# Expert-output combine moved to the tensor engine with diagonal weight matrices, and new hand-shaking for the block store in the expert loop

A Trainium2 kernel in raw Bass, reviewed for correctness before it was run.

## The reference

~~~python
import math
import jax
import jax.numpy as jnp
from jax import lax
import numpy as np
D_MODEL = 1024
BATCH = 1
SEQ = 128
DEPTH = 1
DEC_BATCH = 1
DEC_SEQ = 512
PAST_LEN = 128
GRID_W = 64
RMS_EPS = 1e-6
S5_WIDTH = D_MODEL // 2
S5_GROUP = 16
S5_GROUPS = S5_WIDTH // S5_GROUP
S5_STATE = 64
HG_HEADS = 4
HG_DK = 128
HG_DV = (D_MODEL // 2) // HG_HEADS
HG_WIDTH = HG_HEADS * HG_DV
HG_KW = HG_HEADS * HG_DK
HG_CHUNK = 64
N_EXPERTS = 16
N_GROUPS = 4
EXPERTS_PER_GROUP = N_EXPERTS // N_GROUPS
TOP_K = 2
D_FF = D_MODEL
MOE_BLOCK = 128
IN_COLS = S5_WIDTH + 3 * HG_KW + 2 * HG_WIDTH + 2 * D_MODEL
IN_SPLITS = (S5_WIDTH, S5_WIDTH + HG_KW, S5_WIDTH + 2 * HG_KW, S5_WIDTH + 3 * HG_KW,
             S5_WIDTH + 3 * HG_KW + HG_WIDTH, S5_WIDTH + 3 * HG_KW + 2 * HG_WIDTH,
             S5_WIDTH + 3 * HG_KW + 2 * HG_WIDTH + D_MODEL)
kernel_name = 'hybrid_s5_hgrn2_moe_diffusion_step'
def rmsnorm(x, w):
    xf = x.astype(jnp.float32)
    y = xf * lax.rsqrt(jnp.mean(xf * xf, axis=-1, keepdims=True) + RMS_EPS)
    return y.astype(x.dtype) * w
def adaln(cvec, w_ada, b_ada):
    m = jax.nn.silu(cvec) @ w_ada + b_ada
    return jnp.split(m[:, None, :], 6, axis=-1)
def grid_pos_embed(rows, dtype):
    f32 = jnp.float32
    r = jnp.repeat(jnp.arange(rows, dtype=f32), GRID_W)
    col = jnp.tile(jnp.arange(GRID_W, dtype=f32), rows)
    quarter = D_MODEL // 4
    omega = 1.0 / (10000.0 ** (jnp.arange(quarter, dtype=f32) / quarter))
    def axis_embed(p):
        ang = p[:, None] * omega[None, :]
        return jnp.concatenate([jnp.sin(ang), jnp.cos(ang)], axis=-1)
    return jnp.concatenate([axis_embed(r), axis_embed(col)], axis=-1).astype(dtype)
def s5_scan(bu, lam_bar):
    a = jnp.broadcast_to(lam_bar, bu.shape)
    def combine(e1, e2):
        a1, b1 = e1
        a2, b2 = e2
        return a1 * a2, a2 * b1 + b2
    return lax.associative_scan(combine, (a, bu), axis=1)[1]
def s5_mixer(u, h0, lam_re, lam_im, log_step, b_re, b_im, c_re, c_im, s5_d, w_glu, b_glu):
    f32 = jnp.float32
    bsz, L, _ = u.shape
    uf = u.astype(f32).reshape(bsz, L, S5_GROUPS, S5_GROUP)
    uc = uf.astype(jnp.complex64)
    b_c = lax.complex(b_re.astype(f32), b_im.astype(f32))
    c_c = lax.complex(c_re.astype(f32), c_im.astype(f32))
    total = None
    finals = []
    for d in range(2):
        lam = lax.complex(jnp.minimum(lam_re[d].astype(f32), -1e-4), lam_im[d].astype(f32))
        step = jnp.exp(log_step[d].astype(f32))[:, None]
        lam_bar = jnp.exp(lam * step)
        b_bar = ((lam_bar - 1.0) / lam)[:, :, None] * b_c
        ud = uc if d == 0 else uc[:, ::-1]
        bu = jnp.einsum('blgc,gpc->blgp', ud, b_bar)
        if h0 is not None:
            bu = bu.at[:, 0].add(lam_bar * h0[:, d])
        st = s5_scan(bu, lam_bar)
        finals.append(st[:, -1])
        st = st if d == 0 else st[:, ::-1]
        total = st if total is None else total + st
    y = jnp.einsum('gcp,blgp->blgc', c_c, total).real + s5_d.astype(f32) * uf
    g = jax.nn.gelu(y.reshape(bsz, L, S5_WIDTH))
    out = g * jax.nn.sigmoid(g @ w_glu.astype(f32) + b_glu.astype(f32))
    return out.astype(u.dtype), jnp.stack(finals, axis=1)
def gla_chunked(q, k, v, logf, h0):
    bsz, L, H, _ = q.shape
    dv = v.shape[-1]
    n = L // HG_CHUNK
    def chunks(t):
        return t.reshape(bsz, n, HG_CHUNK, H, t.shape[-1]).transpose(1, 0, 3, 2, 4)
    tri = jnp.tril(jnp.ones((HG_CHUNK, HG_CHUNK), dtype=bool))[:, :, None]
    def step(S, blk):
        qb, kb, vb, gb = blk
        bcum = jnp.cumsum(gb, axis=2)
        rel = bcum[:, :, :, None, :] - bcum[:, :, None, :, :]
        decay = jnp.exp(jnp.where(tri, rel, -jnp.inf))
        att = jnp.einsum('bhtd,bhsd,bhtsd->bhts', qb, kb, decay)
        o = jnp.einsum('bhts,bhsv->bhtv', att, vb) + jnp.einsum('bhtd,bhdv->bhtv', qb * jnp.exp(bcum), S)
        btot = bcum[:, :, -1:]
        S = S * jnp.exp(btot[:, :, 0])[..., None] + jnp.einsum('bhsd,bhsv->bhdv', kb * jnp.exp(btot - bcum), vb)
        return S, o
    S, o = lax.scan(step, h0, (chunks(q), chunks(k), chunks(v), chunks(logf)))
    return o.transpose(1, 0, 3, 2, 4).reshape(bsz, L, H, dv), S
def hgrn2_mixer(q_in, f_fwd, f_bwd, i_in, g_out, h0, lb, norm_w):
    f32 = jnp.float32
    bsz, L, _ = q_in.shape
    q = jax.nn.silu(q_in.astype(f32).reshape(bsz, L, HG_HEADS, HG_DK)) * (HG_DK ** -0.5)
    v = i_in.astype(f32).reshape(bsz, L, HG_HEADS, HG_DV)
    total = None
    finals = []
    for d, f_raw in enumerate((f_fwd, f_bwd)):
        f = lb[d] + (1.0 - lb[d]) * jax.nn.sigmoid(f_raw.astype(f32))
        f = f.reshape(bsz, L, HG_HEADS, HG_DK)
        k, logf = 1.0 - f, jnp.log(f)
        args = (q, k, v, logf) if d == 0 else (q[:, ::-1], k[:, ::-1], v[:, ::-1], logf[:, ::-1])
        s0 = jnp.zeros((bsz, HG_HEADS, HG_DK, HG_DV), f32) if h0 is None else h0[:, d]
        o, S = gla_chunked(*args, s0)
        finals.append(S)
        o = o if d == 0 else o[:, ::-1]
        total = o if total is None else total + o
    o = total * lax.rsqrt(jnp.mean(total * total, axis=-1, keepdims=True) + RMS_EPS)
    o = o.reshape(bsz, L, HG_WIDTH) * norm_w.astype(f32) * jax.nn.silu(g_out.astype(f32))
    return o.astype(q_in.dtype), jnp.stack(finals, axis=1)
def moe_ffn(x, router_w, router_b, w_gate, w_up, w_down):
    f32 = jnp.float32
    n_tok, dm = x.shape
    scores = jax.nn.sigmoid(x.astype(f32) @ router_w.astype(f32))
    sel = (scores + router_b.astype(f32)).reshape(n_tok, N_GROUPS, EXPERTS_PER_GROUP)
    group_score = lax.top_k(sel, 2)[0].sum(-1)
    best = jnp.argmax(group_score, axis=-1)
    in_group = jnp.take_along_axis(sel, best[:, None, None], axis=1)[:, 0]
    _, local = lax.top_k(in_group, TOP_K)
    expert = best[:, None] * EXPERTS_PER_GROUP + local
    wts = jnp.take_along_axis(scores, expert, axis=1)
    wts = wts / jnp.sum(wts, axis=-1, keepdims=True)
    n_slots = n_tok * TOP_K
    flat_e = expert.reshape(-1)
    order = jnp.argsort(flat_e)
    e_sorted = flat_e[order]
    counts = jnp.zeros((N_EXPERTS,), jnp.int32).at[flat_e].add(1)
    padded = (counts + MOE_BLOCK - 1) // MOE_BLOCK * MOE_BLOCK
    pad_end = jnp.cumsum(padded)
    pad_start = pad_end - padded
    raw_start = jnp.cumsum(counts) - counts
    dest = pad_start[e_sorted] + jnp.arange(n_slots, dtype=jnp.int32) - raw_start[e_sorted]
    n_blocks = -(-n_slots // MOE_BLOCK) + N_EXPERTS
    tok = order // TOP_K
    xb = jnp.zeros((n_blocks * MOE_BLOCK, dm), x.dtype).at[dest].set(x[tok])
    blk_expert = jnp.minimum(
        jnp.searchsorted(pad_end, jnp.arange(n_blocks, dtype=jnp.int32) * MOE_BLOCK, side='right'),
        N_EXPERTS - 1)
    def expert_block(args):
        xe, e = args
        return (jax.nn.silu(xe @ w_gate[e]) * (xe @ w_up[e])) @ w_down[e]
    yb = lax.map(expert_block, (xb.reshape(n_blocks, MOE_BLOCK, dm), blk_expert)).reshape(-1, dm)
    y_slot = yb[dest] * wts.reshape(-1)[order][:, None].astype(x.dtype)
    return jax.ops.segment_sum(y_slot, tok, num_segments=n_tok)
def trunk_layer(x, cvec, s5_h0, hg_h0, lb, w_ada, b_ada, norm1_w, norm2_w, w_in,
                lam_re, lam_im, log_step, b_re, b_im, c_re, c_im, s5_d, w_glu, b_glu,
                hg_norm_w, w_br_s5, w_br_hg, w_out, router_w, router_b, w_gate, w_up, w_down):
    shift1, scale1, gate1, shift2, scale2, gate2 = adaln(cvec, w_ada, b_ada)
    h = rmsnorm(x, norm1_w) * (1.0 + scale1) + shift1
    u, q_in, f_fwd, f_bwd, i_in, g_out, gate_s5, gate_hg = jnp.split(h @ w_in, IN_SPLITS, axis=-1)
    y_s5, s5_fin = s5_mixer(u, s5_h0, lam_re, lam_im, log_step, b_re, b_im, c_re, c_im, s5_d, w_glu, b_glu)
    y_hg, hg_fin = hgrn2_mixer(q_in, f_fwd, f_bwd, i_in, g_out, hg_h0, lb, hg_norm_w)
    merged = jax.nn.sigmoid(gate_s5) * (y_s5 @ w_br_s5) + jax.nn.sigmoid(gate_hg) * (y_hg @ w_br_hg)
    x = x + gate1 * (merged @ w_out)
    h = rmsnorm(x, norm2_w) * (1.0 + scale2) + shift2
    bsz, L, _ = x.shape
    ffn = moe_ffn(h.reshape(bsz * L, D_MODEL), router_w, router_b, w_gate, w_up, w_down)
    x = x + gate2 * ffn.reshape(bsz, L, D_MODEL)
    return x, s5_fin, hg_fin
def setup_inputs(seed: int = 0) -> dict:
    key = jax.random.key(seed)
    ks = iter(jax.random.split(key, 40))
    f32 = jnp.float32
    def nrm(shape, scale):
        return scale * jax.random.normal(next(ks), shape, f32)
    G, P = S5_GROUPS, S5_STATE
    n_idx = jnp.arange(P, dtype=f32)
    return {
        'x_prompt': nrm((BATCH, SEQ, D_MODEL), 1.0),
        'x_sample': nrm((DEC_BATCH, DEC_SEQ, D_MODEL), 1.0),
        'state_s5_re': nrm((DEC_BATCH, DEPTH, 2, G, P), 0.3),
        'state_s5_im': nrm((DEC_BATCH, DEPTH, 2, G, P), 0.3),
        'state_hg': nrm((DEC_BATCH, DEPTH, 2, HG_HEADS, HG_DK, HG_DV), 0.3),
        'c': nrm((DEC_BATCH, D_MODEL), 1.0),
        'c_ctx': nrm((D_MODEL,), 1.0),
        'w_ada': nrm((DEPTH, D_MODEL, 6 * D_MODEL), 0.5 * D_MODEL ** -0.5),
        'b_ada': nrm((DEPTH, 6 * D_MODEL), 0.01),
        'norm1_w': 1.0 + nrm((DEPTH, D_MODEL), 0.01),
        'norm2_w': 1.0 + nrm((DEPTH, D_MODEL), 0.01),
        'w_in': nrm((DEPTH, D_MODEL, IN_COLS), D_MODEL ** -0.5),
        's5_lam_re': -0.5 + nrm((DEPTH, 2, G, P), 0.01),
        's5_lam_im': math.pi * n_idx + nrm((DEPTH, 2, G, P), 0.01),
        's5_log_step': jax.random.uniform(next(ks), (DEPTH, 2, G), f32, math.log(1e-3), math.log(1e-1)),
        's5_b_re': nrm((DEPTH, G, P, S5_GROUP), (2 * S5_GROUP) ** -0.5),
        's5_b_im': nrm((DEPTH, G, P, S5_GROUP), (2 * S5_GROUP) ** -0.5),
        's5_c_re': nrm((DEPTH, G, S5_GROUP, P), (2 * P) ** -0.5),
        's5_c_im': nrm((DEPTH, G, S5_GROUP, P), (2 * P) ** -0.5),
        's5_d': nrm((DEPTH, G, S5_GROUP), 0.5),
        's5_w_glu': nrm((DEPTH, S5_WIDTH, S5_WIDTH), S5_WIDTH ** -0.5),
        's5_b_glu': nrm((DEPTH, S5_WIDTH), 0.01),
        'hg_lb_logits': nrm((DEPTH, 2, HG_KW), 0.1),
        'hg_norm_w': 1.0 + nrm((DEPTH, HG_WIDTH), 0.01),
        'w_br_s5': nrm((DEPTH, S5_WIDTH, D_MODEL), S5_WIDTH ** -0.5),
        'w_br_hg': nrm((DEPTH, HG_WIDTH, D_MODEL), HG_WIDTH ** -0.5),
        'w_out': nrm((DEPTH, D_MODEL, D_MODEL), D_MODEL ** -0.5),
        'router_w': nrm((D_MODEL, N_EXPERTS), D_MODEL ** -0.5),
        'router_b': nrm((N_EXPERTS,), 0.01),
        'moe_w_gate': nrm((DEPTH, N_EXPERTS, D_MODEL, D_FF), D_MODEL ** -0.5),
        'moe_w_up': nrm((DEPTH, N_EXPERTS, D_MODEL, D_FF), D_MODEL ** -0.5),
        'moe_w_down': nrm((DEPTH, N_EXPERTS, D_FF, D_MODEL), D_FF ** -0.5),
        'norm_f_w': 1.0 + nrm((D_MODEL,), 0.01),
    }
def reference(x_prompt, x_sample, state_s5_re, state_s5_im, state_hg, c, c_ctx, w_ada, b_ada,
              norm1_w, norm2_w, w_in, s5_lam_re, s5_lam_im, s5_log_step, s5_b_re, s5_b_im,
              s5_c_re, s5_c_im, s5_d, s5_w_glu, s5_b_glu, hg_lb_logits, hg_norm_w, w_br_s5,
              w_br_hg, w_out, router_w, router_b, moe_w_gate, moe_w_up, moe_w_down, norm_f_w):
    f32 = jnp.float32
    probs = jax.nn.softmax(hg_lb_logits.astype(f32), axis=0)
    lower_bounds = jnp.cumsum(probs, axis=0) - probs[0]
    rows = x_sample.shape[1] // GRID_W
    xs = x_sample + grid_pos_embed(rows, x_sample.dtype)[None]
    xp = x_prompt
    new_s5, new_hg = [], []
    for l in range(DEPTH):
        lw = (lower_bounds[l], w_ada[l], b_ada[l], norm1_w[l], norm2_w[l], w_in[l],
              s5_lam_re[l], s5_lam_im[l], s5_log_step[l], s5_b_re[l], s5_b_im[l], s5_c_re[l], s5_c_im[l],
              s5_d[l], s5_w_glu[l], s5_b_glu[l], hg_norm_w[l], w_br_s5[l], w_br_hg[l], w_out[l],
              router_w, router_b, moe_w_gate[l], moe_w_up[l], moe_w_down[l])
        xp, s5_fin, hg_fin = trunk_layer(xp, c_ctx[None], None, None, *lw)
        new_s5.append(s5_fin)
        new_hg.append(hg_fin)
        s5_h0 = lax.complex(state_s5_re[:, l].astype(f32), state_s5_im[:, l].astype(f32))
        xs, _, _ = trunk_layer(xs, c, s5_h0, state_hg[:, l].astype(f32), *lw)
    y_prompt = rmsnorm(xp, norm_f_w)
    y_sample = rmsnorm(xs, norm_f_w)
    s5_all = jnp.stack(new_s5, axis=1)
    new_state_s5_re = s5_all.real.astype(state_s5_re.dtype)
    new_state_s5_im = s5_all.imag.astype(state_s5_im.dtype)
    new_state_hg = jnp.stack(new_hg, axis=1).astype(state_hg.dtype)
    return (y_prompt, y_sample, new_state_s5_re, new_state_s5_im, new_state_hg)
_drawn_inputs = setup_inputs
def setup_inputs(seed=0):
    import zlib
    import numpy as np
    out = dict(_drawn_inputs(seed))
    spreads = {}
    factors = {'state_s5_re': 4.221,
     'state_s5_im': 3.894,
     'state_hg': 25.378,
     'b_ada': 2.894,
     'norm1_w': 5.432,
     'norm2_w': 3.853,
     's5_lam_re': 23.486,
     's5_c_re': 4.122,
     's5_c_im': 4.676,
     's5_w_glu': 3.43,
     's5_b_glu': 8.0,
     'hg_norm_w': 8.0,
     'norm_f_w': 29.385}
    for name, (base, spread) in spreads.items():
        noise = np.random.default_rng([zlib.crc32(name.encode()), seed]).standard_normal(out[name].shape)
        drawn = base * np.exp(spread * noise) if base else spread * noise
        out[name] = jnp.asarray(drawn.astype(out[name].dtype))
    for name, factor in factors.items():
        out[name] = (out[name] * factor).astype(out[name].dtype)
    return out
~~~

## The kernel before

This version passed the check below.

Parts that the change does not touch are left out, as marked.

~~~python
import numpy as np
import concourse.bass as bass
from concourse import mybir
from contextlib import ExitStack
F32 = mybir.dt.float32
I32 = mybir.dt.int32
U8 = mybir.dt.uint8
ALU = mybir.AluOpType
ACT = mybir.ActivationFunctionType
AX = mybir.AxisListType
P = 128
D = 1024
KD = D // P
SAMPLE = 512
PROMPT = 128
TOK = SAMPLE + PROMPT
HALF = TOK // 2
CH = TOK // P
SCH = SAMPLE // P
EPS = 1e-6
BLK = 8
NB = TOK // BLK
SB = SAMPLE // BLK
PB = PROMPT // BLK
GROUPS, STATE, GC = 32, 64, 16
PAIRS = GROUPS // 2
SLOT = 2 * 2 * PAIRS
KW = (2 * BLK - 1) * GC
TWO_PI = 6.283185307179586
MAGIC = 12582912.0
HEADS = 4
LEVELS = 7
TINY = 2.0 ** -60
EXPERTS, EGROUPS, EPG = 16, 4, 4
MB = 64
OVER = (2 * TOK - EXPERTS) // MB
NBLK = EXPERTS + OVER
X_ROWS = (NBLK + 1) * MB
Y_ROWS = NBLK * MB
DFF = 1024
KF = DFF // P
T_ADA1, T_U, T_Q, T_FF, T_FB, T_V, T_ADA2, T_GLU, T_FILL, T_MERGE = 0, 16, 20, 24, 28, 32, 36, 54, 56, 74
TILES = T_MERGE + 3 * KD
RING = 6
ADA_MID = T_GLU - T_ADA2
ADA_END = 48 - 16 - ADA_MID
GRP = 4
K_STEP = 10
SMALL = {}
# ... lines 50 to 56 left out
SMALL_COLS = _at
CONST = {"ident": (0, 128), "ones": (128, 128), "before": (256, 128), "reset_f": (384, 640), "reset_b": (1024, 640),
         "lower": (1664, 16), "eps": (1680, 1), "select": (1682, 2)}
CONST_COLS = 1696
def hybrid_step(nc, x_t, x_rows, pos_rows, small, const, masks, stream, w_out, norm_f, hg_state, router_w,
                w_gate, w_up, w_down, y_rows, s5_new, hg_new):
    ctx = ExitStack()
    with ctx:
        def sem(name):
            return ctx.enter_context(nc.semaphore(name))
# ... lines 67 to 99 left out
        h_t = put("h_t", [P, KD, TOK])
        ring0 = top[0]
        ring = put("weight_ring", [P, RING, KD, P])
        qs0 = top[0]
# ... lines 104 to 146 left out
        y_hg = at("y_hg", pool0 + 20480, [P, HEADS, TOK])
        merged = at("merged", qs0, [P, KD, TOK])
        gates = at("gates", qs0 + 20480, [P, 2, 2, 2, HALF])
        mtmp = at("merge_tmp", qs0 + 30720, [P, 2, HALF])
        diag = at("row_diag", qs0 + 33280, [P, 2, 512])
        a2_row = at("scale2_row", pool0, [P, 2, D])
        b2_row = at("shift2_row", pool0 + 8192, [P, 2, D])
        wo = at("w_out_sb", pool0 + 30720, [P, KD, D])
        xp = at("x_and_pos", pool0 + 63488, [P, 2, 2, D])
        x2 = at("x2", small_end, [P, CH, D])
        g2_row = at("gate2_row", ring0, [P, 2, D])
        nf_row = at("norm_f_row", ring0 + 8192, [P, D])
        g1_row = at("gate1_row", gone, [P, 2, D])
        diag2 = at("row_diag2", ring0 + 12288, [P, 2, 512])
        h2 = at("h2", qs0 + 20480, [P, CH, D])
        h2_t = [at(f"h2_t{c}", ring0 + 12288 + 4096 * c if c < 3 else pool0 + 16384 + 4096 * (c - 3), [P, KD, P])
                for c in range(CH)]
        zero = at("zero", w0, [P, 512])
        ada_rows = at("ada_rows", end, [P, GRP * P])
        assert base + end + 2048 <= nc.sbuf_usable_end
        ada_rows1 = [at(f"ada_rows1_{i}", pool0 + 2048 * i, [P, GRP * P]) for i in range(4)]
        ada_rows2 = [at(f"ada_rows2_{i}", w0 + 2048 * i, [P, GRP * P]) for i in range(3)]
        ada_rows2 += [ada_rows, ada_rows2[0]]
        rt = at("router_tiles", gone, [P, 24, CH * EXPERTS])
        rcmp = at("router_compare", gone + 24 * 320, [P, 2, CH * EXPERTS * EPG])
        rint = at("router_ints", gone + 24 * 320 + 2560, [P, 64], I32)
        rms2 = at("row_rms", gone + 24 * 320 + 2560 + 256, [P, 8 * CH])
        rw = at("router_w_sb", gone + 24 * 320 + 2560 + 448, [P, KD, EXPERTS])
        assert gone + 24 * 320 + 2560 + 448 + 512 <= small_end
        w_slot = [at(f"expert_w{s}", end - (s + 1) * 4096, [P, KD, P]) for s in range(3 * KF)]
        x_blk = at("x_block", qs0, [P, D])
        x_blk_t = at("x_block_t", qs0 + 4096, [P, KD, MB])
        act_t = at("act_t", qs0 + 8192, [P, KF, MB])
        y_blk = at("y_block", qs0 + 12288, [P, 512])
        silu = at("silu_tmp", qs0 + 16384, [P, 2, MB])
        got = [at(f"gathered{i}", pool0 + i * 4096, [P, D]) for i in range(2 * CH)]
        fin = [at(f"final{i}", pool0 + (10 + i) * 4096, [P, D]) for i in range(CH)]
        fsq = at("final_sq", pool0 + 15 * 4096, [P, D])
        ps = ctx.enter_context(nc.psum_tensor("ps", [P, 8, 512], F32))
        def pair(job):
            n = job % 3
            return ps[:, 2 * n:2 * n + 2, 0:HALF]
        def pair_flat(job):
            n = job % 3
            return ps[:, 2 * n:2 * n + 2, :]
        def bank(job):
            return ps[:, 6 + job % 2, :]
        u_dram = nc.dram_tensor("u_scratch", [4, P, BLK, NB], F32, kind="Internal").ap()
        g_dram = nc.dram_tensor("g_scratch", [GROUPS, GC, BLK, NB], F32, kind="Internal").ap()
        x_sorted = nc.dram_tensor("x_sorted", [X_ROWS, D], F32, kind="Internal").ap()
        y_sorted = nc.dram_tensor("y_sorted", [Y_ROWS, D], F32, kind="Internal").ap()
# ... lines 198 to 223 left out
        u_loaded = sem("u_loaded")
        zeroed = sem("zeroed")
        for_act = sem("for_act")
        m_ready = sem("m_ready")
        kc_ready = sem("kc_ready")
        w_loaded = sem("w_loaded")
        scan_done = sem("scan_done")
        g_stored = sem("g_stored")
        g_loaded = sem("g_loaded")
        y_s5_ready = sem("y_s5_ready")
        hg0_in = sem("hg0_in")
        states_ready = sem("states_ready")
        rw_in = sem("rw_in")
        x_blk_in = sem("x_blk_in")
        y_copied = sem("y_copied")
        y_free = sem("y_free")
        xt_done = sem("xt_done")
        y_stored = sem("y_stored")
        blocks_done = sem("blocks_done")
        got_in = [sem(f"got_in{s}") for s in range(CH)]
        c_ready = sem("c_ready")
        step_ready = sem("step_ready")
        lb_sub = sem("lb_sub")
        lb_exp = sem("lb_exp")
        x_ready = sem("x_ready")
        sq_ready = sem("sq_ready")
        angle_ready = sem("angle_ready")
        sin_ready = sem("sin_ready")
        f_pos = sem("f_pos")
        f_log = sem("f_log")
        glu_used = sem("glu_used")
        b_ready = sem("b_ready")
        dec_ready = sem("dec_ready")
        e_sub = sem("e_sub")
        e_exp = sem("e_exp")
        for_dve = sem("for_dve")
        node_ready = sem("node_ready")
        dve_took = sem("dve_took")
        osq_ready = sem("osq_ready")
# ... lines 263 to 265 left out
        silu_ready = sem("silu_ready")
        x3_ready = sem("x3_ready")
        fss_sum = sem("fss_sum")
        fss_ready = sem("fss_ready")
# ... lines 270 to 287 left out
        A = {}
# ... lines 289 to 293 left out
        V = {}
# ... lines 295 to 304 left out
        def bc(ap, axis, m):
            shape = list(ap.shape)
            return ap.unsqueeze(axis).broadcast_to(tuple(shape[:axis] + [m] + shape[axis:]))
        ident, ones = con("ident"), con("ones")
        TOTAL, DEST = NBLK, NBLK + 1
        START = DEST + 2 * CH
        IN_MERGE = 12
# ... lines 312 to 318 left out
        STEPS = [(d, l) for d in range(2) for l in range(LEVELS)]
# ... lines 320 to 332 left out
        def _(sp):
# ... lines 334 to 377 left out
                    sp.dma_start(w_slot[3 * f + 1][:, :, :], w_up[bass.ds(e, 1), f, :, :, :]
                                 .rearrange("a p k c -> p (a k) c")).then_inc(gu_in[f], 16)
                    sp.wait_ge(down_done, b * KF + (f + 1))
                    sp.dma_start(w_slot[3 * f + 2][:, :, :], w_down[bass.ds(e, 1), f, :, :, :]
                                 .rearrange("a p k c -> p (a k) c")).then_inc(dn_in[f], 16)
            for c in range(CH):
                sp.wait_ge(fin_ready, c + 1)
                sp.dma_start(y_rows[c, :, :], fin[c][:, :]).then_inc(out_done, 16)
            sp.wait_ge(out_done, 16 * CH)
            sp.wait_ge(s5_out, 16)
        def dest(c, j):
            return rint[:, DEST + CH * j + c:DEST + 1 + CH * j + c]
        def toeplitz(eng, which, loaded):
            for s in which:
                lo = (BLK - 1 - s) * GC
                for r in range(4):
                    eng.dma_start(wt[s * GC:(s + 1) * GC, r, :, :],
                                  kc[r * 32:r * 32 + GC, :, lo:lo + P]).then_inc(loaded, 16)
        ZEROED = 16 * (X_ROWS // P + (OVER * MB + P - 1) // P)
        @block.gpsimd
        def _(pool):
            steps = [0]
            def done(ins):
                steps[0] += 1
                ins.then_inc(pool_step, 1)
                pool.wait_ge(pool_step, steps[0])
            pool.wait_ge(masks_in, 16)
            nc.gpsimd.tensor_copy(mask[:, :, :], mask_f[:, :, :]).then_inc(mask_ready, 1)
            pool.wait_ge(mask_ready, 1)
            pool.wait_ge(act_took, A["u"] + 4)
            pool.dma_start(u_dram.rearrange("m p s b -> p m (s b)"),
                           u_perm[:, :, :, :].rearrange("p m s b -> p m (s b)")).then_inc(u_stored, 16)
            pool.wait_ge(u_stored, 16)
            u_src = u_dram.rearrange("m p s b -> (m p) s b").rearrange("(g c) s b -> s c g b", c=GC)
            for s in range(BLK):
                pool.dma_start(uf[s * GC:(s + 1) * GC, :, :], u_src[s, :, :, :]).then_inc(u_loaded, 16)
            done(nc.gpsimd.memset(zero[:, :], 0.0))
            for r in range(0, X_ROWS, P):
                pool.dma_start(x_sorted[r:r + P, :].rearrange("r (h d) -> r h d", h=2), bc(zero[:, :], 1, 2))\
                    .then_inc(zeroed, 16)
            for r in range(EXPERTS * MB, Y_ROWS, P):
                n = min(P, Y_ROWS - r)
                pool.dma_start(y_sorted[r:r + n, :].rearrange("r (h d) -> r h d", h=2), bc(zero[0:n, :], 1, 2))\
                    .then_inc(zeroed, 16)
            pool.wait_ge(zeroed, ZEROED)
            pool.wait_ge(kc_ready, 1)
            toeplitz(pool, range(BLK), w_loaded)
            pool.wait_ge(scan_done, 1)
            pool.dma_start(s5_new, xh[:, NB, :]).then_inc(s5_out, 16)
            pool.wait_ge(act_took, A["y"] + 4)
            g_dst = g_dram.rearrange("g c t b -> t c g b")
            for t8 in range(BLK):
                pool.dma_start(g_dst[t8, :, :, :], yg[t8 * GC:(t8 + 1) * GC, :, :]).then_inc(g_stored, 16)
            pool.wait_ge(g_stored, 16 * BLK)
            pool.dma_start(g_t[:, :, :], g_dram.rearrange("g c t b -> (g c) (t b)")
                           .rearrange("(m p) n -> p m n", p=P)).then_inc(g_loaded, 16)
            pool.wait_ge(y_s5_ready, 1)
            pool.dma_start(st[:, 0, 0, :, :], hg_state[0, :, :, :].rearrange("h d v -> d h v")).then_inc(hg0_in, 16)
            pool.dma_start(st[:, 1, SCH - 1, :, :], hg_state[1, :, :, :].rearrange("h d v -> d h v"))\
                .then_inc(hg0_in, 16)
            pool.wait_ge(states_ready, 1)
            for d in range(2):
                pool.dma_start(hg_new[d, :, :, :].rearrange("h d v -> d h v"), st[:, d, SCH, :, :])\
                    .then_inc(hg_out, 16)
            pool.dma_start(rw[:, :, :], router_w).then_inc(rw_in, 16)
            pool.wait_ge(zeroed, ZEROED)
            pool.wait_ge(dest_ready, 1)
            pool.wait_ge(h2_ready, CH)
            for c in range(CH):
                for j in range(2):
                    pool.indirect_dma_start(out=x_sorted, out_offset=bass.IndirectOffsetOnAxis(ap=dest(c, j), axis=0),
                                            in_=h2[:, c, :], in_offset=None).then_inc(x_scattered, 16)
            pool.wait_ge(x_scattered, 16 * 2 * CH)
            pool.wait_ge(route_ready, 1)
            pool.dma_start(x_blk[0:MB, :], x_sorted[0:MB, :]).then_inc(x_blk_in, 16)
            pool.sem_inc(y_copied, 1)
            pool.sem_inc(y_free, 1)
            blocks = pool.value_load(rint[0:1, TOTAL:TOTAL + 1], min_val=EXPERTS, max_val=NBLK)
            with pool.Fori(0, NBLK) as i:
                with pool.If(i < blocks):
                    pool.wait_ge(xt_done, i + 1)
                    pool.dma_start(x_blk[0:MB, :], x_sorted[bass.ds(i * MB + MB, MB), :]).then_inc(x_blk_in, 16)
                    pool.wait_ge(y_copied, i + 2)
                    for half in range(2):
                        pool.dma_start(y_sorted[bass.ds(i * MB, MB), 512 * half:512 * half + 512],
                                       y_blk[MB * half:MB * half + MB, :]).then_inc(y_stored, 16)
                    pool.wait_ge(y_stored, i * 32 + 32)
                    pool.sem_inc(y_free, 1)
                pool.nop()
            pool.wait_ge(x_blk_in, blocks * 16 + 16)
            pool.sem_inc(blocks_done, 1)
            pool.wait_ge(blocks_done, 1)
            for c in range(CH):
                for j in range(2):
                    pool.indirect_dma_start(out=got[2 * c + j][:, :], out_offset=None, in_=y_sorted,
                                            in_offset=bass.IndirectOffsetOnAxis(ap=dest(c, j), axis=0))\
                        .then_inc(got_in[c], 16)
        @block.scalar
        def _(act):
            eps = con("eps")
            act.wait_ge(small_in, 16)
            act.wait_ge(c_zeroed, 1)
            nc.scalar.activation(csil[:, :, 0:2], par("cvec").rearrange("p (k v) -> p k v", v=2), ACT.Silu)\
                .then_inc(c_ready, 1)
            nc.scalar.activation(lt[:, 2, :], par("log_step"), ACT.Exp).then_inc(step_ready, 1)
            act.wait_ge(lb_sub, 1)
            nc.scalar.activation(lb[:, :], lb[:, :], ACT.Exp).then_inc(lb_exp, 1)
            def take(job, out, func, src=None, **kw):
                act.wait_ge(for_act, job + 1)
                nc.scalar.activation(out, pair(job) if src is None else src, func, **kw).then_inc(act_took, 1)
            def take_rows(job, out, count):
                take(job, out[:, 0:count * P], ACT.Copy, pair_flat(job)[:, 0, 0:count * P])
# ... lines 490 to 501 left out
            for k in range(KD):
                act.wait_ge(xs_ready, k + 1)
                for cv, (lo, hi) in enumerate(((0, SAMPLE), (SAMPLE, TOK))):
                    last = nc.scalar.activation(h_t[:, k, lo:hi], x_tt[:, k, lo:hi], ACT.Identity,
                                                bias=mod[:, k, cv:cv + 1])
                last.then_inc(h_ready, 1)
            def halves(ap):
# ... lines 509 to 517 left out
            for n in range(8):
                d, ri, half = n // 4, n // 2 % 2, n % 2
                job = A["gt"] + n
                take(job, gt[:, d, ri, 8 * half:8 * half + 8, :].rearrange("p (a i) c -> p a (i c)", a=2), ACT.Copy,
                     pair_flat(job))
            for n in range(8):
                d, ri, half = n // 4, n // 2 % 2, n % 2
                job = A["x"] + n
                c0 = d * 32 + ri * PAIRS + 8 * half
                src = pair(job).rearrange("p a (i b) -> p a i b", b=NB)
                act.wait_ge(for_act, job + 1)
# ... lines 529 to 642 left out
            with act.Fori(0, NBLK) as i:
                with act.If(i < blocks):
                    for f in range(KF):
                        act.wait_ge(gu_done, i * KF + f + 1)
                        nc.scalar.activation(silu[:, f % 2, :], ps[:, f % 2, 0:MB], ACT.Silu).then_inc(silu_ready, 1)
                    act.wait_ge(xt_done, i + 2)
                    copy_x()
                act.nop()
            for c in range(CH):
                act.wait_ge(x3_ready, c + 1)
                nc.scalar.activation(fsq[:, :], fin[c][:, :], ACT.Square, accum_out=rms2[:, 16 + c:17 + c])\
                    .then_inc(fss_sum, 1)
# ... lines 655 to 658 left out
        def _(dve):
# ... lines 660 to 680 left out
            def norm2(c):
# ... lines 682 to 684 left out
                done(vec.scalar_tensor_tensor(h2[:, c, :], x2[:, c, :], rms2[:, 8 + c:9 + c], a2_row[:, cv, :],
                                                    ALU.mult, ALU.mult))
                vec.tensor_tensor(h2[:, c, :], h2[:, c, :], b2_row[:, cv, :], ALU.add).then_inc(h2_ready, 1)
            def final(c):
                dve.wait_ge(fss_ready, c + 1)
# ... lines 690 to 866 left out
            for d in range(2):
                f_all, k_all = (ff, kf) if d == 0 else (fb, kb)
                note(vec.tensor_scalar(k_all[:, :, :], f_all[:, :, :], -1.0, 1.0, ALU.mult, ALU.add))
                done(vec.tensor_scalar(ex[:, :, :], f_all[:, :, :], TINY, 1.0 / TINY, ALU.min, ALU.mult))
                vec.tensor_scalar(f_all[:, :, :], f_all[:, :, :], TINY, None, ALU.max).then_inc(f_pos, 1)
                dve.wait_ge(f_log, d + 1)
                done(vec.tensor_tensor(f_all[:, :, :], f_all[:, :, :], ex[:, :, :], ALU.add))
# ... lines 874 to 997 left out
            ROWS = ((g1_row, mod[:, 16:24, :]), (a2_row, scale2[:, :, :]), (b2_row, mod[:, 24:32, :]),
# ... lines 999 to 1025 left out
            for c in range(CH):
                cv = 0 if c < SCH else 1
                dve.wait_ge(xp_in[c % 2], 32 * (c // 2) + (32 if c < SCH else 16))
                if c < SCH:
                    done(vec.tensor_tensor(xp[:, c % 2, 0, :], xp[:, c % 2, 0, :], xp[:, c % 2, 1, :], ALU.add))
                for half in range(2):
                    job = V["wo"] + 2 * c + half
                    cols = slice(512 * half, 512 * half + 512)
                    dve.wait_ge(for_dve, job + 1)
                    took(vec.tensor_tensor(x2[:, c, cols], bank(job), g1_row[:, cv, cols], ALU.mult), job)
                vec.tensor_tensor(x2[:, c, :], x2[:, c, :], xp[:, c % 2, 0, :], ALU.add).then_inc(x2_ready, 1)
                norm2(c)
            def tile3(n, m=EXPERTS):
                return rt[:, n, 0:CH * m].rearrange("p (c e) -> p c e", c=CH)
            N_SC, N_SEL, N_RANK, N_GS, N_GR, N_M, N_W, N_D5, N_POS, N_CAR, N_CNT, N_OV, N_INC, N_OB, N_START, \
                N_AFTER, N_ROW, N_T1, N_T2, N_A, N_B = range(21)
            cmp1 = rcmp[:, 0, :].rearrange("p (g j k) -> p g j k", j=EPG, k=EPG)
# ... lines 1043 to 1056 left out
            ranks(rt[:, N_RANK, :].rearrange("p (g j) -> p g j", j=EPG), sel, CH * EGROUPS)
            done(vec.tensor_scalar(rt[:, N_RANK, :], rt[:, N_RANK, :], 1.5, None, ALU.is_lt))
            done(vec.tensor_tensor(rt[:, N_T1, :], rt[:, N_SEL, :], rt[:, N_RANK, :], ALU.mult))
            done(vec.tensor_reduce(rt[:, N_GS, 0:20], rt[:, N_T1, :].rearrange("p (g j) -> p g j", j=EPG), AX.X, ALU.add))
            ranks(rt[:, N_GR, 0:20].rearrange("p (g j) -> p g j", j=EGROUPS),
                  rt[:, N_GS, 0:20].rearrange("p (g j) -> p g j", j=EGROUPS), CH)
            done(vec.tensor_scalar(rt[:, N_GR, 0:20], rt[:, N_GR, 0:20], 0.5, None, ALU.is_lt))
            vec.tensor_tensor(rt[:, N_M, :].rearrange("p (g j) -> p g j", j=EPG),
                              rt[:, N_RANK, :].rearrange("p (g j) -> p g j", j=EPG), bc(rt[:, N_GR, 0:20], 2, EPG),
# ... lines 1066 to 1085 left out
            cnt, ov, inc, ob, start, after = (rt[:, n, 0:16] for n in (N_CNT, N_OV, N_INC, N_OB, N_START, N_AFTER))
            more = TOK // MB - 1
            over = rcmp[:, 0, 0:EXPERTS * more].rearrange("p (e j) -> p e j", e=EXPERTS)
            done(vec.tensor_scalar(ov, cnt, 1.0 / MB, None, ALU.mult))
            done(vec.tensor_tensor(over, bc(ov, 2, more), bc(par("count")[:, 1:1 + more], 1, EXPERTS), ALU.is_gt))
            done(vec.tensor_reduce(ov, over, AX.X, ALU.add))
# ... lines 1092 to 1094 left out
            done(vec.tensor_tensor(after, inc, par("count")[:, 1:EXPERTS + 1], ALU.add))
            done(vec.scalar_tensor_tensor(tile3(N_ROW), bc(start, 1, CH), float(MB), tile3(N_POS), ALU.mult, ALU.add))
            big = float(1 << 20)
            done(vec.tensor_scalar(rt[:, N_T1, :], rt[:, N_M, :], -big, big, ALU.mult, ALU.add))
# ... lines 1099 to 1102 left out
            for j, n in enumerate((N_A, N_B)):
                done(vec.tensor_tensor(tile3(n), tile3(n), bc(rt[:, N_D5, 5 * j:5 * j + 5], 2, EXPERTS), ALU.is_equal))
                done(vec.tensor_tensor(rt[:, n, :], rt[:, n, :], rt[:, N_W, :], ALU.mult))
                done(vec.tensor_reduce(rt[:, N_GS, 20 + 5 * j:25 + 5 * j], tile3(n), AX.X, ALU.add))
            vec.tensor_copy(rint[:, DEST:DEST + 2 * CH], rt[:, N_D5, 0:10]).then_inc(dest_ready, 1)
            own = bc(par("count")[:, 0:NBLK], 2, EXPERTS)
            r1 = rcmp[:, :, :].rearrange("p a n -> p (a n)")[:, 0:NBLK * EXPERTS].rearrange("p (j e) -> p j e", j=NBLK)
            done(vec.tensor_tensor(r1, own, bc(after, 1, NBLK), ALU.is_ge))
            done(vec.tensor_reduce(rt[:, N_T1, 0:NBLK], r1, AX.X, ALU.add))
            note(vec.tensor_copy(rint[:, 0:NBLK], rt[:, N_T1, 0:NBLK]))
            note(vec.tensor_copy(rint[:, TOTAL:TOTAL + 1], after[:, EXPERTS - 1:EXPERTS]))
            done(vec.tensor_scalar(rint[:, START:START + EXPERTS], start, -1.0, None, ALU.add))
            vec.nop().then_inc(route_ready, 1)
            make_diag(IN_MERGE)
            for n in range(IN_MERGE, 16):
                if n + 1 < 16:
                    make_diag(n + 1)
                take_row(n)
            blocks = dve.value_load(rint[0:1, TOTAL:TOTAL + 1], min_val=EXPERTS, max_val=NBLK)
            with dve.Fori(0, NBLK) as i:
                with dve.If(i < blocks):
                    for f in range(KF):
                        dve.wait_ge(silu_ready, i * KF + f + 1)
                        vec.tensor_tensor(act_t[:, f, :], silu[:, f % 2, :], ps[:, 2 + f % 2, 0:MB], ALU.mult)\
                            .then_inc(prod_ready, 1)
                    dve.wait_ge(down_done, i * KF + KF)
                    dve.wait_ge(y_free, i + 1)
                    vec.tensor_copy(y_blk[:, :], ps[:, 4, :]).then_inc(y_copied, 1)
                dve.nop()
            w_of = rt[:, N_GS, 20:30]
            for c in range(CH):
                cv = 0 if c < SCH else 1
                dve.wait_ge(got_in[c], 32)
                done(vec.tensor_scalar(got[2 * c][:, :], got[2 * c][:, :], w_of[:, c:c + 1], None, ALU.mult))
                done(vec.scalar_tensor_tensor(got[2 * c][:, :], got[2 * c + 1][:, :], w_of[:, 5 + c:6 + c],
                                              got[2 * c][:, :], ALU.mult, ALU.add))
                done(vec.tensor_tensor(got[2 * c][:, :], got[2 * c][:, :], g2_row[:, cv, :], ALU.mult))
                vec.tensor_tensor(fin[c][:, :], got[2 * c][:, :], x2[:, c, :], ALU.add).then_inc(x3_ready, 1)
                if c >= 1:
                    final(c - 1)
            final(CH - 1)
        @block.tensor
        def _(pe):
            mm = nc.tensor.matmul
            def act_bank(job):
                if job >= 3:
                    pe.wait_ge(act_took, job - 2)
            def dve_bank(job):
                if job >= 2:
                    pe.wait_ge(dve_took, job - 1)
            owed = [0]
            def free_tiles(n=1):
                owed[0] += n
            def first(ins):
                if owed[0]:
                    ins.then_inc(tile_used, owed[0])
# ... lines 1159 to 1162 left out
            def project(job, t, used=1, by_row=False):
                act_bank(job)
                w = tile(t)
                for k in range(KD):
                    if by_row:
                        pe.wait_ge(h_ready, k + 1)
                    for a in range(2):
                        last = mm(pair(job)[:, a, :], w[:, k, :], h_t[:, k, a * HALF:(a + 1) * HALF],
                                  start=(k == 0), stop=(k == KD - 1))
                        if k == 0 and a == 0:
# ... lines 1173 to 1175 left out
            def half_project(job, t, a):
                act_bank(job)
                w = tile(t)
                for k in range(KD):
                    last = mm(pair(job)[:, a, :], w[:, k, :], h_t[:, k, a * HALF:(a + 1) * HALF], start=(k == 0),
                              stop=(k == KD - 1))
                    if k == 0:
# ... lines 1183 to 1186 left out
            def ada(job, t0, count):
                act_bank(job)
                for j in range(count):
                    w = tile(t0 + j)
                    for k in range(KD):
                        rows = slice(32 * (k % 4), 32 * (k % 4) + 32)
                        last = mm(pair_flat(job)[rows, 0, j * P:(j + 1) * P], csil[:, k, :], w[:, k, :],
                                  start=(k < 4), stop=(k >= 4))
                        if k == 0:
# ... lines 1196 to 1198 left out
            def select(job, raw, rows, j0, count):
                pe.wait_ge(act_took, raw + 1)
                for j in range(count):
                    last = mm(bank(job)[:, 2 * (j0 + j):2 * (j0 + j) + 2], rows[:, j * P:(j + 1) * P],
                              con("select"), start=True, stop=True)
                return last
# ... lines 1205 to 1216 left out
            for k in range(KD):
                for a in range(2):
                    last = mm(pair(A["ss1"])[:, a, :], ones, x_sq[:, k, a * HALF:(a + 1) * HALF], start=(k == 0),
                              stop=(k == KD - 1))
                    if k == 0 and a == 0:
# ... lines 1222 to 1232 left out
            for n in range(8):
                d, ri, half = n // 4, n // 2 % 2, n % 2
                job = A["gt"] + n
                pe.wait_ge(gpre_ready, d + 1)
# ... lines 1237 to 1409 left out
            def spread(n):
                job = row_job(n)
                pe.wait_ge(row_diag, n + 1)
                dve_bank(job)
                mm(bank(job), ones, (diag if n < IN_MERGE else diag2)[:, n % 2, :], start=True, stop=True).then_inc(for_dve, 1)
            pe.wait_ge(y_s5_ready, 1)
            for m in range(KD):
                for w in range(2):
# ... lines 1418 to 1422 left out
                    for a in range(2):
                        job = br_job(2 * m + w, a)
                        dve_bank(job)
                        for k in range(4):
                            last = mm(bank(job)[:, 0:HALF], br[:, 4 * w + k, :], y[:, k, a * HALF:(a + 1) * HALF],
                                      start=(k == 0), stop=(k == 3))
                            if k == 0:
# ... lines 1430 to 1436 left out
            def turn_h2(c):
# ... lines 1438 to 1440 left out
                for k in range(KD):
                    last = nc.tensor.transpose(pair_flat(job)[:, k // 4, (k % 4) * P:(k % 4 + 1) * P],
                                               h2[:, c, k * P:(k + 1) * P], ident)
                last.then_inc(for_act, 1)
            def logits(c):
# ... lines 1446 to 1448 left out
                for k in range(KD):
                    last = mm(pair_flat(job)[:, 0, 0:EXPERTS], h2_t[c][:, k, :], rw[:, k, :], start=(k == 0),
                              stop=(k == KD - 1))
                last.then_inc(for_act, 1)
# ... lines 1453 to 1455 left out
            for c in range(CH):
                for half in range(2):
                    job = V["wo"] + 2 * c + half
                    dve_bank(job)
                    for k in range(KD):
                        last = mm(bank(job), merged[:, k, c * P:(c + 1) * P], wo[:, k, 512 * half:512 * half + 512],
                                  start=(k == 0), stop=(k == KD - 1))
                    last.then_inc(for_dve, 1)
# ... lines 1464 to 1477 left out
            dve_bank(job)
            mm(bank(job)[:, 0:80], con("before"), rt[:, 5, :], start=True, stop=True)
            mm(bank(job)[:, 80:160], ones, rt[:, 5, :], start=True, stop=True).then_inc(for_dve, 1)
            for n in range(IN_MERGE, 16):
                spread(n)
            pe.wait_ge(route_ready, 1)
            pe.wait_ge(dve_took, row_job(15) + 1)
            blocks = pe.value_load(rint[0:1, TOTAL:TOTAL + 1], min_val=EXPERTS, max_val=NBLK)
            def transpose_x():
                for k in range(KD):
                    last = nc.tensor.transpose(ps[:, 6, k * MB:(k + 1) * MB], x_blk[0:MB, k * P:(k + 1) * P],
                                               ident[0:MB, 0:MB])
                last.then_inc(xt_done, 1)
            pe.wait_ge(x_blk_in, 16)
            transpose_x()
            with pe.Fori(0, NBLK) as i:
                with pe.If(i < blocks):
                    e = pe.value_load(rint[0:1, bass.ds(i, 1)], min_val=0, max_val=EXPERTS - 1)
                    pe.wait_ge(xt_copied, i + 1)
                    def down(f):
                        pe.wait_ge(prod_ready, i * KF + f + 1)
                        pe.wait_ge(dn_in[f], e * 16 + 16)
                        if f == 0:
                            pe.wait_ge(y_copied, i + 1)
                        for half in range(2):
                            last = mm(ps[MB * half:MB * half + MB, 4, :], act_t[:, f, :],
                                      w_slot[3 * f + 2][:, 4 * half:4 * half + 4, :].rearrange("p k c -> p (k c)"),
                                      start=(f == 0), stop=(f == KF - 1))
                        last.then_inc(down_done, 1)
                    for f in range(KF):
                        pe.wait_ge(gu_in[f], e * 32 + 32)
                        if f >= 2:
                            pe.wait_ge(prod_ready, i * KF + f - 1)
                        if f == KF - 1:
                            pe.wait_ge(x_blk_in, i * 16 + 32)
                        for w in range(2):
                            for k in range(KD):
                                for g in range(2):
                                    cols = slice(64 * g, 64 * g + 64)
                                    last = mm(ps[cols, 2 * w + f % 2, 0:MB], w_slot[3 * f + w][:, k, cols],
                                              x_blk_t[:, k, :], start=(k == 0), stop=(k == KD - 1))
                        last.then_inc(gu_done, 1)
                        if f == KF - 1:
                            transpose_x()
                        if f >= 1:
                            down(f - 1)
                    down(KF - 1)
                pe.nop()
def _tiles(w, n):
    k = w.shape[0] // P
    return w.reshape(k, P, n, P).transpose(2, 1, 0, 3)
def _constants():
    cst = np.zeros((P, CONST_COLS), np.float32)
    cst[:, 0:128] = np.eye(P)
    cst[:, 128:256] = 1.0
    cst[:, 256:384] = np.triu(np.ones((P, P)), 1)
    t = np.arange(TOK)
    cst[:, 384:1024] = (t % P != 0)
    cst[:, 1024:1664] = (t % P != P - 1)
    cst[:, 1664:1680] = np.tril(np.ones((EPG, EPG)), -1).reshape(-1)
    cst[:, 1680] = EPS
    for v in range(2):
        cst[v::32, 1682 + v] = 1.0
    masks = np.zeros((P, 2 * LEVELS, P), np.float32)
    s, t = np.arange(P)[:, None], np.arange(P)[None, :]
    for l in range(LEVELS):
        half = (P // 2) >> l
        left = (s // (2 * half) == t // (2 * half)) & (s // half % 2 == 0) & (t // half % 2 == 1)
        masks[:, l] = left
        masks[:, LEVELS + l] = left.T
    return cst, masks
def _positions():
# ... lines 1550 to 1552 left out
    def embed(n):
        ang = np.arange(n, dtype=np.float32)[:, None] * omega[None, :].astype(np.float32)
        return np.concatenate([np.sin(ang), np.cos(ang)], axis=-1).astype(np.float32)
    row, col = embed(SAMPLE // grid_w), embed(grid_w)
    full = np.concatenate([np.repeat(row, grid_w, axis=0), np.tile(col, (SAMPLE // grid_w, 1))], axis=-1)
    return row, col, full
def kernel(**inputs):
# ... lines 1560 to 1574 left out
    fill("lam_im", by_state(a["s5_lam_im"][0]))
    fill("log_step", by_state(np.broadcast_to(a["s5_log_step"][0][:, :, None], (2, GROUPS, STATE))))
    fill("b_re", by_pair(a["s5_b_re"][0]))
    fill("b_im", by_pair(a["s5_b_im"][0]))
# ... lines 1579 to 1593 left out
    fill("s5_d", sd.reshape(P, 8))
    fill("router_b", a["router_b"][None, :])
    fill("pos_row", row.T.reshape(4, P, 8).transpose(1, 0, 2).reshape(P, 32))
    fill("pos_col", col.T.reshape(4, P, 64).transpose(1, 0, 2).reshape(P, 256))
    fill("id16", np.tile(np.concatenate([np.eye(GC), np.zeros((GC, GC))]), (4, 1)))
    fill("count", np.arange(48)[None, :])
    ada = _tiles(a["w_ada"][0], 48)
    w_in = _tiles(a["w_in"][0], 40)
# ... lines 1602 to 1628 left out
    for name, x in ins.items():
        x = np.ascontiguousarray(x)
        arrays["in_" + name] = x
        args.append(nc.dram_tensor("in_" + name, x.shape, mybir.dt.from_np(x.dtype), kind="ExternalInput").ap())
    for name, shape in outs.items():
        args.append(nc.dram_tensor("out_" + name, shape, F32, kind="ExternalOutput").ap())
# ... lines 1635 to 1642 left out
~~~

## The change

The weighted sum of each token's two gathered expert rows moves from the vector engine to the tensor engine. The routing weights are expanded once into ten diagonal matrices, and two accumulating matmuls per 512-column half form the sum in PSUM, so the vector engine only multiplies by the gate row and adds the residual. In the expert loop the wait for a block's store moves from the end of its trip into the next trip, after the next `x_blk` load is issued. To give that wait a uniform threshold, the last two zero-fill DMAs of `y_sorted` count on `y_stored`.

~~~diff
--- before.py
+++ after.py
@@ -161,8 +161,9 @@
         h2 = at("h2", qs0 + 20480, [P, CH, D])
         h2_t = [at(f"h2_t{c}", ring0 + 12288 + 4096 * c if c < 3 else pool0 + 16384 + 4096 * (c - 3), [P, KD, P])
                 for c in range(CH)]
         zero = at("zero", w0, [P, 512])
+        w_diag = at("weight_diag", ring0 + 16384, [P, 2 * CH, P])
         ada_rows = at("ada_rows", end, [P, GRP * P])
         assert base + end + 2048 <= nc.sbuf_usable_end
         ada_rows1 = [at(f"ada_rows1_{i}", pool0 + 2048 * i, [P, GRP * P]) for i in range(4)]
         ada_rows2 = [at(f"ada_rows2_{i}", w0 + 2048 * i, [P, GRP * P]) for i in range(3)]
@@ -240,8 +241,11 @@
         xt_done = sem("xt_done")
         y_stored = sem("y_stored")
         blocks_done = sem("blocks_done")
         got_in = [sem(f"got_in{s}") for s in range(CH)]
+        w_diag_ready = sem("w_diag_ready")
+        summed = sem("summed")
+        sum_took = sem("sum_took")
         c_ready = sem("c_ready")
         step_ready = sem("step_ready")
         lb_sub = sem("lb_sub")
         lb_exp = sem("lb_exp")
@@ -392,9 +396,9 @@
                 lo = (BLK - 1 - s) * GC
                 for r in range(4):
                     eng.dma_start(wt[s * GC:(s + 1) * GC, r, :, :],
                                   kc[r * 32:r * 32 + GC, :, lo:lo + P]).then_inc(loaded, 16)
-        ZEROED = 16 * (X_ROWS // P + (OVER * MB + P - 1) // P)
+        ZEROED = 16 * (X_ROWS // P + (OVER * MB + P - 1) // P - 2)
         @block.gpsimd
         def _(pool):
             steps = [0]
             def done(ins):
@@ -417,10 +421,11 @@
                     .then_inc(zeroed, 16)
             for r in range(EXPERTS * MB, Y_ROWS, P):
                 n = min(P, Y_ROWS - r)
                 pool.dma_start(y_sorted[r:r + n, :].rearrange("r (h d) -> r h d", h=2), bc(zero[0:n, :], 1, 2))\
-                    .then_inc(zeroed, 16)
+                    .then_inc(zeroed if r < Y_ROWS - 2 * P else y_stored, 16)
             pool.wait_ge(zeroed, ZEROED)
+            pool.wait_ge(y_stored, 32)
             pool.wait_ge(kc_ready, 1)
             toeplitz(pool, range(BLK), w_loaded)
             pool.wait_ge(scan_done, 1)
             pool.dma_start(s5_new, xh[:, NB, :]).then_inc(s5_out, 16)
@@ -450,22 +455,22 @@
             pool.wait_ge(x_scattered, 16 * 2 * CH)
             pool.wait_ge(route_ready, 1)
             pool.dma_start(x_blk[0:MB, :], x_sorted[0:MB, :]).then_inc(x_blk_in, 16)
             pool.sem_inc(y_copied, 1)
-            pool.sem_inc(y_free, 1)
             blocks = pool.value_load(rint[0:1, TOTAL:TOTAL + 1], min_val=EXPERTS, max_val=NBLK)
             with pool.Fori(0, NBLK) as i:
                 with pool.If(i < blocks):
                     pool.wait_ge(xt_done, i + 1)
                     pool.dma_start(x_blk[0:MB, :], x_sorted[bass.ds(i * MB + MB, MB), :]).then_inc(x_blk_in, 16)
+                    pool.wait_ge(y_stored, i * 32 + 32)
+                    pool.sem_inc(y_free, 1)
                     pool.wait_ge(y_copied, i + 2)
                     for half in range(2):
                         pool.dma_start(y_sorted[bass.ds(i * MB, MB), 512 * half:512 * half + 512],
                                        y_blk[MB * half:MB * half + MB, :]).then_inc(y_stored, 16)
-                    pool.wait_ge(y_stored, i * 32 + 32)
-                    pool.sem_inc(y_free, 1)
                 pool.nop()
             pool.wait_ge(x_blk_in, blocks * 16 + 16)
+            pool.wait_ge(y_stored, blocks * 32 + 32)
             pool.sem_inc(blocks_done, 1)
             pool.wait_ge(blocks_done, 1)
             for c in range(CH):
                 for j in range(2):
@@ -1117,8 +1122,10 @@
             for n in range(IN_MERGE, 16):
                 if n + 1 < 16:
                     make_diag(n + 1)
                 take_row(n)
+            vec.tensor_tensor(w_diag[:, :, :], bc(ident, 1, 2 * CH), bc(rt[:, N_GS, 20:30], 2, P), ALU.mult)\
+                .then_inc(w_diag_ready, 1)
             blocks = dve.value_load(rint[0:1, TOTAL:TOTAL + 1], min_val=EXPERTS, max_val=NBLK)
             with dve.Fori(0, NBLK) as i:
                 with dve.If(i < blocks):
                     for f in range(KF):
@@ -1128,17 +1135,15 @@
                     dve.wait_ge(down_done, i * KF + KF)
                     dve.wait_ge(y_free, i + 1)
                     vec.tensor_copy(y_blk[:, :], ps[:, 4, :]).then_inc(y_copied, 1)
                 dve.nop()
-            w_of = rt[:, N_GS, 20:30]
             for c in range(CH):
                 cv = 0 if c < SCH else 1
-                dve.wait_ge(got_in[c], 32)
-                done(vec.tensor_scalar(got[2 * c][:, :], got[2 * c][:, :], w_of[:, c:c + 1], None, ALU.mult))
-                done(vec.scalar_tensor_tensor(got[2 * c][:, :], got[2 * c + 1][:, :], w_of[:, 5 + c:6 + c],
-                                              got[2 * c][:, :], ALU.mult, ALU.add))
-                done(vec.tensor_tensor(got[2 * c][:, :], got[2 * c][:, :], g2_row[:, cv, :], ALU.mult))
-                vec.tensor_tensor(fin[c][:, :], got[2 * c][:, :], x2[:, c, :], ALU.add).then_inc(x3_ready, 1)
+                dve.wait_ge(summed, c + 1)
+                vec.tensor_tensor(fin[c][:, :].rearrange("p (a n) -> p a n", a=2), ps[:, 2 * (c % 2):2 * (c % 2) + 2, :],
+                                  g2_row[:, cv, :].rearrange("p (a n) -> p a n", a=2), ALU.mult).then_inc(sum_took, 1)
+                dve.wait_ge(sum_took, c + 1)
+                vec.tensor_tensor(fin[c][:, :], fin[c][:, :], x2[:, c, :], ALU.add).then_inc(x3_ready, 1)
                 if c >= 1:
                     final(c - 1)
             final(CH - 1)
         @block.tensor
@@ -1522,8 +1527,18 @@
                         if f >= 1:
                             down(f - 1)
                     down(KF - 1)
                 pe.nop()
+            pe.wait_ge(w_diag_ready, 1)
+            for c in range(CH):
+                pe.wait_ge(got_in[c], 32)
+                if c >= 2:
+                    pe.wait_ge(sum_took, c - 1)
+                for half in range(2):
+                    for j in range(2):
+                        last = mm(ps[:, 2 * (c % 2) + half, :], w_diag[:, CH * j + c, :],
+                                  got[2 * c + j][:, 512 * half:512 * half + 512], start=(j == 0), stop=(j == 1))
+                last.then_inc(summed, 1)
 def _tiles(w, n):
     k = w.shape[0] // P
     return w.reshape(k, P, n, P).transpose(2, 1, 0, 3)
 def _constants():
~~~

## The check

The check is the build for the chip, then a run in the instruction-level simulator with its race detector on. The run must end, and the outputs must be finite and agree with the reference within bounds. The ways it can end:

A. it passes
B. a data race: two accesses to the same memory (SBUF, PSUM or DRAM) that nothing orders, a PSUM bank conflict among them
C. a semaphore race: a wait that different increments can meet, or an increment or clear that is not ordered with a wait and can change what the wait sees
D. deadlock or hang: instructions wait on each other for ever, whether the build finds the cycle, the simulator stops, or the run times out
E. NaN or inf turns up in an output or on the way
F. wrong values: finite, but they differ from the reference by more than the check allows
G. a read of memory that was never written or still holds another tile's data, or an access out of bounds
H. the build refuses the kernel: no space, an operand or instruction that the hardware rules do not allow, or a check of the builder such as low-precision accumulation
I. the chip stops the program with an error

## The review, before the run

**Zero-fill counts.** `NBLK` is 35, `X_ROWS` 2304 and `Y_ROWS` 2240. The first loop issues 18 DMAs. The second runs r = 1024, 1152, …, 2176, which is 10 DMAs. With `r < Y_ROWS - 2 * P` = 1984, eight go to `zeroed` (last r = 1920) and two to `y_stored` (2048 and 2176). So `zeroed` reaches 16·26, which equals `ZEROED` = 16·(18+10−2). `y_stored` reaches 32, and `pool.wait_ge(y_stored, 32)` needs both DMAs in full.

**y_stored in the loop.** Trip i waits for `i * 32 + 32`. The only increments in flight then are the two stores of trip i−1, and the most the semaphore can hold is 32 + 32i. The wait therefore means both have landed, and a partial count cannot meet it. After the loop `blocks * 32 + 32` covers the last pair before `blocks_done`, so the gathers read finished rows.

**y_blk and y_free.** Pool raises `y_free` to i+1 only after the stores of trip i−1 have landed, and DVE overwrites `y_blk` only after `dve.wait_ge(y_free, i + 1)`. The removed initial increment is replaced by trip 0, where the threshold is already met.

**Deadlock.** In trip i pool needs `xt_done` i+1, which comes from before the loop or from trip i−1. It then issues the `x_blk` load and frees `y_blk`, and only afterwards waits for `y_copied` i+2. PE needs that load at f = 7, and DVE needs `y_free` and `down_done`. No cycle results. `x_blk_in` still has one load outstanding at a time.

**w_diag placement.** It takes ring0+16384 to ring0+21504. `g2_row`, `nf_row` and `diag2` end at ring0+16384, and `qs0` is ring0+24576. The overlap is with `h2_t[1]` and `h2_t[2]`, whose readers are the `logits` matmuls. The routing weights depend on every chunk's logits through ACT, so DVE's write follows those reads. `diag2` already reuses `h2_t[0]` on the same basis. The `w_slot` tiles lie above the live `x_blk`/`silu` area, so they do not reach the ring.

**w_diag contents.** Both operands broadcast to [128, 10, 128]. Columns 20:30 of `N_GS` are complete after `done(...)` and are not rewritten in the lines shown. Index `CH * j + c` matches the old `w_of[:, c]` and `w_of[:, 5 + c]`. A diagonal matrix is its own transpose, so out[p, n] = w[p]·got[p, n].

**PSUM banks 0 to 3.** In the loop ACT reads the gate banks 0 and 1, and DVE reads the up banks 2 and 3. PE's last `down(KF - 1)` waits for `prod_ready` of the final product, and that product waited on `silu_ready`. Every old reader is therefore ordered before the first combine matmul. ACT's last `copy_x` reads bank 6 only. Each half has its own bank with `start=(j == 0)`, so no other open group is cleared.

**Combine alternation.** Chunk c uses banks 2(c%2) and 2(c%2)+1. For c = 2, 3, 4, PE waits for `sum_took` ≥ 1, 2, 3, which are the takes of c−2. DVE waits for `summed` c+1, set by the last of four in-order matmuls. It waits for `sum_took` before reading `fin[c]` back.

**Gathered rows.** PE waits for 32 on `got_in[c]`, both gathers of that chunk. All indices point to stored rows. This matters because 0·NaN would now spread across partitions.

**Operand rules.** Each matmul output is 512 fp32, one bank. The DVE multiply has one PSUM input, and its two-bank pattern has the same form as `pair_flat`. PE's accesses are legal, and `rt`, `N_GS` and `w_diag` are in scope.

**Numerics.** The products stay fp32, and the off-diagonal terms add exact zeros.

**Least trusted place.** This is `w_diag` over `h2_t[1]` and `h2_t[2]`, since the DVE wait on the scores is among the omitted lines. The data dependence requires that wait, and the previous version passed with `diag2` relying on it.

A 0.88, B 0.05, C 0.02, D 0.01, E 0.005, F 0.015, G 0.01, H 0.01, I 0.00

Forecast: A

## The result

The version passed the check. It also gave the right result on a Trainium2 chip.

## An earlier try

An earlier version of this change failed with a data race:

~~~text
RaceCondition: Single-core race (core 0)
WRITE(toeplitz_79) without proper synchronization with prior op READ(zero_125) that updates y_stored to 16, but this WRITE only waited on y_stored >= 0. Both are SDMA packets (numbered per (queue, engine) ring, over the whole run, in the order their producers registered them): prior is packets on SWDGE queue 0 (qPoolDynamic) engines 0,1,2,3,4,5,6,7,8,9,10,11,12,13,14,15 (#35 on engine 0); current is packets on SWDGE queue 0 (qPoolDynamic) engines 0,1,2,3,4,5,6,7,8,9,10,11,12,13,14,15 (#37 on engine 0): the two DMAs spray these bytes over their engines differently (or the simulator does not kno [cut]
Prior Instruction I-480 :  PL DMACopy out=[dt.float32@y_sorted_set+2097152:[[512, 256], [1, 1], [1, 512]]] in=[dt.float32@zero_125_set:[[512, 128], [0, 2], [1, 512]]] queue=qPoolDynamic mode=Copy oob_is_err=True cce_op=AluOpType.bypass single_packet=False ant_dge_precooked=False  update:S[y_stored]+=16
[cut]
~~~

From that version to this one:

~~~diff
--- before.py
+++ after.py
@@ -418,18 +418,19 @@
             done(nc.gpsimd.memset(zero[:, :], 0.0))
             for r in range(0, X_ROWS, P):
                 pool.dma_start(x_sorted[r:r + P, :].rearrange("r (h d) -> r h d", h=2), bc(zero[:, :], 1, 2))\
                     .then_inc(zeroed, 16)
             for r in range(EXPERTS * MB, Y_ROWS, P):
                 n = min(P, Y_ROWS - r)
                 pool.dma_start(y_sorted[r:r + n, :].rearrange("r (h d) -> r h d", h=2), bc(zero[0:n, :], 1, 2))\
                     .then_inc(zeroed if r < Y_ROWS - 2 * P else y_stored, 16)
             pool.wait_ge(zeroed, ZEROED)
+            pool.wait_ge(y_stored, 32)
             pool.wait_ge(kc_ready, 1)
             toeplitz(pool, range(BLK), w_loaded)
             pool.wait_ge(scan_done, 1)
             pool.dma_start(s5_new, xh[:, NB, :]).then_inc(s5_out, 16)
             pool.wait_ge(act_took, A["y"] + 4)
             g_dst = g_dram.rearrange("g c t b -> t c g b")
             for t8 in range(BLK):
                 pool.dma_start(g_dst[t8, :, :, :], yg[t8 * GC:(t8 + 1) * GC, :, :]).then_inc(g_stored, 16)
             pool.wait_ge(g_stored, 16 * BLK)
~~~

## Which parts matter

Each of these was run through the same check:

- the change without its part at lines 421 to 454 (from `.then_inc(zeroed, 16)`) of the kernel before: failed with a semaphore race ("SemaphoreRace: Pool (I-483) waits for semaphore $147 zeroed >= 416, which can be met by Pool (I-454) (incremented it to 16), Pool (I-455) (incremented it to 32), Pool (I-456) (incremented it to 48), Pool (I-457) (incremented it to 64), Pool (I-458) (incremented it to 80), Pool (I-459) (incremented it to 96), Pool (I-460) (incremented it to 112), Pool (I-461) (incremented it to 128), Pool (I-462) (incremented it to 144), Pool (I-463) (incremented it to 160), Pool (I-464) (incremented it to 176), Pool (I-465) (incremented it to 192), Pool (I-466) (incremen")
- the change without its part at lines 464 to 1121 (from `pool.wait_ge(y_stored, i * 32 + 32)`) of the kernel before: failed with a data race ("RaceCondition: Single-core race (core 0) / READ(y_sorted) without proper synchronization with prior op WRITE(y_sorted) that updates y_stored to 912, but this READ only waited on y_stored >= 896. Both are SDMA packets (numbered per (queue, engine) ring, over the whole run, in the order their producers registered them): prior is packets on SWDGE queue 0 (qPoolDynamic) engines 0,1,2,3,4,5,6,7,8,9,10,11,12,13,14,15 (#177 on engine 0); current is packet #180 on SWDGE queue 0 (qPoolDynamic) engine 2: one is a single packet on engine 2 and the other is sprayed ")
- the change without its part at lines 1132 to 1526 (from `w_of = rt[:, N_GS, 20:30]`) of the kernel before: passed the check

## Why

**`zero` before the Toeplitz weights.** The two last zero-fill DMAs of `y_sorted` (r = 2048 and 2176) now count on `y_stored`. They still read the SBUF tile `zero`. `toeplitz(pool, range(BLK), w_loaded)` then writes other data over the same bytes.

`pool.wait_ge(zeroed, ZEROED)` covers only the other 26 fills. What orders the last two reads before the write is `pool.wait_ge(y_stored, 32)`.

The earlier try lacked exactly that line. The detector reported the write to `toeplitz_79` against the read of `zero_125` "that updates y_stored to 16". Its destination offset 2097152 is row 2048 of 1024 elements, the first of the two moved fills. Adding the one line is the whole difference to the version that passes.

**The count behind `ZEROED`.** There are 18 + 10 = 28 fills. Eight of the ten in the second loop satisfy `r < Y_ROWS - 2 * P` (1984), so `zeroed` ends at 16·26 = 416, which is `ZEROED`.

With the part at lines 421 to 454 left out, all 28 fills raise `zeroed` to 448 while the wait stays at 416. Any 416 of 448 could meet it, and the run stopped with a semaphore race on that wait. That span also holds the added `pool.wait_ge(y_stored, 32)` and the removal of the initial `pool.sem_inc(y_free, 1)`, so this run too shows only the first failure.

**The stores and the gathers.** With the 32 from the fills, trip i's `pool.wait_ge(y_stored, i * 32 + 32)` covers the stores of trips up to i−1 and never trip i's own pair. The last pair needs `pool.wait_ge(y_stored, blocks * 32 + 32)` after the loop.

With the part at lines 464 to 1121 left out, that wait is gone. The gather had waited only for 896 = 27·32 + 32, while a store of the last trip raises `y_stored` to 912. So 28 blocks ran, and the full count is 928.

That span also holds the removal of the old end-of-trip wait and `y_free` increment, and it reaches the place where the `w_diag` multiply is inserted. The run therefore shows the first failure and does not isolate a single line.

**`y_blk`.** Pool raises `y_free` to i+1 only after the head-of-trip wait, and DVE's copy needs `dve.wait_ge(y_free, i + 1)`. Keeping the initial `pool.sem_inc(y_free, 1)` would let DVE pass `dve.wait_ge(y_free, i + 1)` one trip early. That slip alone was not run.

**The combine.** PE's `got_in[c]` wait covers both gathers of a chunk. Banks 0 to 3 are free because PE's last `down(KF - 1)` waited for the final product, which follows ACT's last `silu` read. Chunks alternate bank pairs, and `pe.wait_ge(sum_took, c - 1)` protects the reuse by c = 2, 3, 4. Without that wait, PE could write a bank DVE still reads (not run).

With the part at lines 1132 to 1526 left out, the old DVE combine also passed. So the new block-store order does not depend on the new combine.

**`w_diag`.** It occupies ring0+16384 to ring0+21504, over `h2_t[1]` and the start of `h2_t[2]`. The routing weights come from the logits that read those tiles. The exact DVE wait is among the lines left out, so the full run's pass stands in for it.

**Not settled.** No run removes the head-of-trip wait, the `y_free` change or the `w_diag` ordering alone.

## On a chip

The version also gave the right result on a Trainium2 chip, so for the values of that run nothing is left open. A race like that of the earlier try need not show on every chip run: the Trainium skill's page "DMA: Bandwidth & Descriptors" says that nothing orders DMAs across the 16 engines and that only the full semaphore increment means the data has landed. The earlier try is not shown on a chip.

## The review in hindsight

The forecast of A was right. The deciding steps were the counts: 26 fills against `ZEROED`, 32 + 32i against the head-of-trip wait, and `blocks * 32 + 32` before `blocks_done`. The part-removed runs failed at the first and third of these.

There is one real gap. On the added wait the review says only "`pool.wait_ge(y_stored, 32)` needs both DMAs in full". That counts the semaphore but never says what the wait protects.

By counting alone the line looks redundant, since trip 0 waits for 32 itself. Its work is to hold the Toeplitz DMAs off the bytes of `zero`, and the earlier try shows it is essential. The placement of `wt` is left out. The visible sign was the order of lines: in the old kernel `pool.wait_ge(zeroed, ZEROED)` already stood ahead of `toeplitz`, long before the scatter repeats it.

The review named `w_diag` over `h2_t` as the least trusted place. Its reasoning there rested on the data dependence, which the pass does not contradict.

## What to carry to other kernels

When a DMA's completion is moved to another semaphore, list every buffer it reads as well as the one it writes, and check that each later overwrite of the source is still ordered after that DMA, here by a wait on the new semaphore. Recount the old semaphore as well: a threshold below the total of the increments that nothing orders and that may already be in flight at the wait can be met by different subsets. When a store's wait moves into the next trip, the last trip's store must still be ordered before the first reader, here by its own wait after the loop.
